# A change to a kernel

A Trainium2 kernel in raw Bass. Each change is traced through the code before it is run; then its result is given, and at the end why.

## The inputs

From the reference program:

~~~python
D_MODEL = 1024
BATCH = 1
SEQ = 128
DEPTH = 2
DEC_BATCH = 1
DEC_SEQ = 256
PAST_LEN = 128
GRID_W = 64
EPS = 1e-6
CONV_CH = 512
CONV_WIDTH = 31
N_Q_HEADS = 8
N_KV_HEADS = 2
Q_PER_KV = N_Q_HEADS // N_KV_HEADS
HEAD_DIM = 128
Q_BLOCK = 128
ROPE_THETA = 10000.0
ATTN_WIDTH = N_Q_HEADS * HEAD_DIM
KV_WIDTH = N_KV_HEADS * HEAD_DIM
IN0_WIDTH = 2 * CONV_CH + ATTN_WIDTH + 2 * KV_WIDTH
OUT0_WIDTH = CONV_CH + ATTN_WIDTH
SPLIT0 = [CONV_CH, 2 * CONV_CH, 2 * CONV_CH + ATTN_WIDTH, 2 * CONV_CH + ATTN_WIDTH + KV_WIDTH]
RET_HEADS = 8
RET_DK = 128
RET_DV = 256
RET_CHUNK = 128
RET_QK_WIDTH = RET_HEADS * RET_DK
RET_V_WIDTH = RET_HEADS * RET_DV
IN1_WIDTH = 2 * RET_QK_WIDTH + 3 * RET_V_WIDTH
SPLIT1 = [RET_QK_WIDTH, 2 * RET_QK_WIDTH, 2 * RET_QK_WIDTH + RET_V_WIDTH, 2 * RET_QK_WIDTH + 2 * RET_V_WIDTH]
N_GROUPS = 4
EXPERTS_PER_GROUP = 4
N_EXPERTS = N_GROUPS * EXPERTS_PER_GROUP
EXPERT_FF = 512
TOP_K = 2
~~~

The reference program's inputs, by name, type and shape:

~~~text
x_prompt: float32 [1, 128, 1024]
x_sample: float32 [1, 256, 1024]
cache_k0: float32 [1, 2, 128, 128]
cache_v0: float32 [1, 2, 128, 128]
state_ret_fwd1: float32 [1, 8, 128, 256]
state_ret_bwd1: float32 [1, 8, 128, 256]
c: float32 [1, 1024]
c_ctx: float32 [1024]
norm_mix_g0: float32 [1024]
mod_w0: float32 [1024, 6144]
mod_b0: float32 [6144]
in_w0: float32 [1024, 2560]
conv_w0: float32 [31, 512]
conv_b0: float32 [512]
conv_norm_g0: float32 [512]
conv_norm_b0: float32 [512]
q_norm_g0: float32 [128]
k_norm_g0: float32 [128]
out_w0: float32 [1536, 1024]
norm_ffn_g0: float32 [1024]
moe_grp_w0: float32 [1024, 4]
moe_grp_b0: float32 [4]
moe_rtr_w0: float32 [4, 1024, 4]
moe_rtr_b0: float32 [4, 4]
moe_w_gate0: float32 [16, 1024, 512]
moe_w_up0: float32 [16, 1024, 512]
moe_w_down0: float32 [16, 512, 1024]
norm_mix_g1: float32 [1024]
mod_w1: float32 [1024, 6144]
mod_b1: float32 [6144]
in_w1: float32 [1024, 8192]
ret_decay_fwd1: float32 [8]
ret_decay_bwd1: float32 [8]
out_w1: float32 [2048, 1024]
norm_ffn_g1: float32 [1024]
moe_grp_w1: float32 [1024, 4]
moe_grp_b1: float32 [4]
moe_rtr_w1: float32 [4, 1024, 4]
moe_rtr_b1: float32 [4, 4]
moe_w_gate1: float32 [16, 1024, 512]
moe_w_up1: float32 [16, 1024, 512]
moe_w_down1: float32 [16, 512, 1024]
final_norm_g: float32 [1024]
~~~

## The kernel

This version passes the check below. Parts that the changes do not touch are left out, as marked.

~~~python
from contextlib import ExitStack
import numpy as np
import concourse.bass as bass
from concourse import mybir
F32 = mybir.dt.float32
I32 = mybir.dt.int32
U32 = mybir.dt.uint32
ALU = mybir.AluOpType
ACT = mybir.ActivationFunctionType
AX = mybir.AxisListType.X
P = 128
D = 1024
KD = D // P
TT = 3
NT = TT * P
SLOT = 4096
NRING = 6
NSLOT = 8
# ... lines 19 to 23 left out
MODW, MODS = 2048, 4
# ... lines 25 to 33 left out
NG, EG, NE = 4, 4, 16
PAIRS = NE // 2
FF = 512
CAP = 64
OVC = CAP // 2
OVS = (NT - CAP) // OVC
MORE = 10
DIRECT = PAIRS - 2
# ... lines 42 to 74 left out
RET = plan_retention()
# ... lines 76 to 79 left out
def plan_taps():
    left, order, prior = {}, [], None
    for n in range(3 * TAPS):
# ... lines 83 to 86 left out
        order.append((b, left[b]))
        left[b] += 1
        prior = b
    return order
# ... lines 91 to 102 stand in the diff
            STREAM.append((kind, layer, c))
            PLACE.append(slots[i % len(slots)])
# ... lines 105 to 109 left out
    done = {key: max(n for n, k in enumerate(use) if k == key) for key in first}
    held = [None] * 5
    for key in first:
# ... lines 113 to 119 stand in the diff
        if key and key not in seen:
# ... lines 121 to 127 stand in the diff
BEFORE = [max([j for j in range(i) if PLACE[j] == PLACE[i]], default=None) for i in range(len(STREAM))]
JOBS = {}
# ... lines 130 to 145 left out
STEPS = ((5, 4, 1), (9, 4, 5))
# ... lines 147 to 155 left out
PAIR_NO = {st: n for n, st in enumerate(STEPS1)}
# ... lines 157 to 165 left out
UNTIL = {e: n for n, e in enumerate(SHARED)}
# ... lines 167 to 172 left out
def backbone_kernel(nc, x_in, cst, par, fgain, cache_k, cache_v, st_in, mod_w, in_w, out_w, w_gate,
                    w_up, w_down, y_out, new_k, new_v, st_out):
    with ExitStack() as ctx:
        def sb(name, shape, dt=F32):
            return ctx.enter_context(nc.sbuf_tensor(name, shape, dt))[:]
        def sem(name):
            return ctx.enter_context(nc.semaphore(name))
# ... lines 180 to 183 left out
        gate_row = sb("gate_row", [P, 2, D])
        C = sb("C", [P, C_ALL])
        V = sb("V", [P, V_ALL])
        cond = sb("cond", [P, KD, 32])
        modc = sb("modc", [P, 2, 48, 2])
        gain = sb("gain", [P, 4, KD, 2])
        stat = sb("stat", [P, 64])
        counts = sb("counts", [P, PAIRS], I32)
        idx = sb("idx", [P, PAIRS], U32)
        idx2 = sb("idx2", [P, 2, TT], U32)
        brow = sb("brow", [P, PAIRS], I32)
        AREA = LOW + 2 * SLOT
        area = sb("area", [P, AREA])
        ident, ones = C[:, C_ID:C_ID + P], C[:, C_ONE:C_ONE + P]
# ... lines 198 to 204 stand in the diff
            o = LOW + (i - NRING) * SLOT
            return area[:, o:o + SLOT]
# ... lines 207 to 223 left out
        h, G, hid, hidT = m(TT, D), m(2, D), m(FF), m(4, P)
# ... lines 225 to 229 left out
        xn = h
        parts = ysb[:, 0:NT].rearrange("p (a b) -> p a b", a=TT)
        diag_f = G.rearrange("p a b -> p (a b)").rearrange("p (c k j) -> p c k j", c=2, k=KD)
        hc = cutter((hT.rearrange("p a b -> p (a b)"), KD * NT))
        gT, gT_ov, y_ov = hc(KD, P), hc(KD, P), hc(D)
        over = y_ov[:, 0:TT * NE * OVS].rearrange("p (a b) -> p a b", b=OVS)
        more = y_ov[:, 512:512 + PAIRS * OVS].rearrange("p (a b) -> p a b", b=OVS)
        tri = y_ov[:, 640:640 + PAIRS * PAIRS].rearrange("p (a b) -> p a b", b=PAIRS)
        gT_few = gT_ov.rearrange("p a b -> p (a b)")[:, NT:NT + KD * UROWS].rearrange("p (a b) -> p a b", a=KD)
        selT = gT_ov.rearrange("p a b -> p (a b)")[:, 0:NT].rearrange("p (a b) -> p a b", a=TT)
# ... lines 240 to 246 stand in the diff
        vv = a0(4, KH, HD)
        kT = a0(KH, 4, P)
        kc = a0(KH, HD)
        qT, ctap = a0(QH, NT), a0(2, CVN)
        oT = slot(5)[:, 0:QH * NT].rearrange("p (a b) -> p a b", a=QH)
        diag_0 = slot(5)[:, 0:2 * D].rearrange("p (c k j) -> p c k j", c=2, k=KD)
        tm = tmp2.rearrange("p a b c -> p (a b c)")
        squares = slot(5)[:, 2 * D:2 * D + 4 * HD]
        qk_cos, qk_sin = (slot(5)[:, 3 * D + 512 * i:3 * D + 512 * i + 512].rearrange("p (a t n) -> p a t n", a=2, t=2)
                          for i in range(2))
        sig = tm[:, 0:CB * NT].rearrange("p (a b) -> p a b", a=CB)
# ... lines 258 to 269 left out
        v1.append(s7(TT, 512))
# ... lines 271 to 274 left out
        sg1.append(a1(2, TT, 512))
        mixT, mix, stout, rtmp = a1(4, NT), a1(TT, DV), a1(2, DV), a1(2, 512)
        qtok = yr.rearrange("p a b c -> p a (b c)")
        smask_v = smask.rearrange("p a b c -> p (a b c)").rearrange("p (a b) -> p a b", a=TT)
# ... lines 279 to 285 stand in the diff
            "sumsq", "rms", "xn_ready", "xnT_mm", "hT_dve", "hT_act", "x_ready"))
        diag_ready, gate_mm, gate_copied, proj_mm, out_slot, out_mm, out_add = map(sem, (
            "diag_ready", "gate_mm", "gate_copied", "proj_mm", "out_slot", "out_mm", "out_add"))
        sig_done, glu_done, qk_copied, qk_sq, qk_rms, qk_ready, qkT_mm, qkT_copied = map(sem, (
            "sig_done", "glu_done", "qk_copied", "qk_sq", "qk_rms", "qk_ready", "qkT_mm", "qkT_copied"))
        s_mm, s_max, exp_done, pr_ready, prT_mm, prT_copied, o_mm, o_copied, kv_out = map(sem, (
            "s_mm", "s_max", "exp_done", "pr_ready", "prT_mm", "prT_copied", "o_mm", "o_copied", "kv_out"))
        pad_zero, conv_pool, conv_dve, ln_mm, ln_var, ln_std, z_ready, zT_mm, aT_ready = map(sem, (
            "pad_zero", "conv_pool", "conv_dve", "ln_mm", "ln_var", "ln_std", "z_ready", "zT_mm", "aT_ready"))
        router_part, router_copied = sem("router_part"), sem("router_copied")
        router_mm, route_d, route_e, mem_ready, rank_mm, counts_ready, hback_mm, h_copied = map(sem, (
            "router_mm", "route_d", "route_e", "mem_ready", "rank_mm", "counts_ready", "hback_mm", "h_copied"))
        sel_ready, idx_mm, idx_ready, h_stored, gath_mm, gath_copied, egate_mm, eup_mm, silu_done, hid_ready = map(sem, (
            "sel_ready", "idx_mm", "idx_ready", "h_stored", "gath_mm", "gath_copied", "egate_mm", "eup_mm", "silu_done",
            "hid_ready"))
        hidT_mm, hidT_copied, down_mm, y_copied, pair_stored, rows_ready, y1_scaled = map(sem, (
            "hidT_mm", "hidT_copied", "down_mm", "y_copied", "pair_stored", "rows_ready", "y1_scaled"))
        early_ready = sem("early_ready")
        qk_inv = sem("qk_inv")
        hsum_ready, term_ready, prod_mm, sums_done = map(sem, ("hsum_ready", "term_ready", "prod_mm", "sums_done"))
        prod_copied = sem("prod_copied")
        yd_filled, combined, selw_ready, selT_mm, selT_copied, y_gated, scat_mm, x_added = map(sem, (
            "yd_filled", "combined", "selw_ready", "selT_mm", "selT_copied", "y_gated", "scat_mm", "x_added"))
        g_loaded = [sem("g_loaded0"), sem("g_loaded1")]
        y1_back, y2_back = ([sem(f"y{i}_back{t}") for t in range(TT)] for i in (1, 2))
        expert_free = [sem("gate_free"), sem("up_free"), sem("down_free")]
        ov_pe, ov_act, ov_dve, ov_key, ov_stored = map(sem, ("ov_pe", "ov_act", "ov_dve", "ov_key", "ov_stored"))
        ov_picks = sem("ov_picks")
        dec_ready, mask_exp, mask_ready, job_copied, rope_done, turn_mm, turn_copied = map(sem, (
            "dec_ready", "mask_exp", "mask_ready", "job_copied", "rope_done", "turn_mm", "turn_copied"))
        kd_ready, rA_mm, smask_ready, st1_ready, rB_mm, yr_ready, yr_sq, yr_rms, mix_ready = map(sem, (
            "kd_ready", "rA_mm", "smask_ready", "st1_ready", "rB_mm", "yr_ready", "yr_sq", "yr_rms", "mix_ready"))
        mixT_mm, mixT_copied, stout_ready, state_out = map(sem, ("mixT_mm", "mixT_copied", "stout_ready", "state_out"))
        st_loaded = [sem("st_loaded0"), sem("st_loaded1")]
        y_ready, y_stored, fg_loaded = sem("y_ready"), sem("y_stored"), sem("fg_loaded")
        dve_chain, pool_chain = sem("dve_chain"), sem("pool_chain")
        def target(step):
            part = int(step[1])
            dst = sg1[part % 2][:, "fb".index(step[0]), :, :] if step[0] in "fb" else {
                "q": qtok, "k": ktok, "v": v1[part % 2]}[step[0]]
            return dst.rearrange("p a b -> p (a b)")
        def need(eng, s, value):
            if not isinstance(value, int) or value > 0:
                eng.wait_ge(s, value)
        def cols(t):
            return slice(t * P, (t + 1) * P)
# ... lines 332 to 338 stand in the diff
            return slot(PLACE[i]).rearrange("p (k n) -> p k n", n=MODW if kind == "mod" else D if wide else 512)
        def released(eng, i):
            kind, l, c = STREAM[i]
            if kind == "mod":
                eng.wait_ge(mod_mm, 12 * l + c + 1)
            elif kind == "in":
                eng.wait_ge(proj_mm, JOBS[(l, c, CB - 1 if l == 0 and c < 2 else TT - 1)])
            elif kind == "out" and l == 0:
                s = [1, 2, 0].index(c)
                eng.wait_ge(out_slot if s < 2 else out_mm, s + 1 if s < 2 else 6)
            elif kind == "out":
                eng.wait_ge(out_mm, 6 + OUT_NO[("out", c, 5)])
            else:
                eng.wait_ge(expert_free[c % 6 // 2], PAIRS * l + c // 6 + 1)
        block = ctx.enter_context(nc.Block())
        @block.sync
        def _(sp):
            def fill(i, src):
                sp.dma_start(slot(PLACE[i]), src).then_inc(ring_loaded[PLACE[i]], 16)
# ... lines 358 to 360 left out
            def expert(l, c):
                return (w_gate, w_up, w_down)[c % 6 // 2][l][c // 6 * 2 + c % 2]
            def kept(l, k):
                if l == 0 and k == 5:
                    sp.wait_ge(out_slot, 2)
                elif l == 0 and k > 5:
                    sp.wait_ge(o_mm, 2 * TT)
                    sp.wait_ge(kv_out, 64)
                    sp.wait_ge(conv_pool, 1)
                elif l == 1 and k == SUMS:
                    sp.wait_ge(proj_mm, LAST_JOB)
                    sp.wait_ge(sums_done, 6 * len(STEPS1) - 4)
                elif l == 1 and k == 4:
                    sp.wait_ge(mix_ready, 6)
                    sp.wait_ge(rB_mm, TT * 6)
                elif l == 1 and k == 6:
                    sp.wait_ge(rA_mm, 3 * RH)
                    sp.wait_ge(smask_ready, RH)
                    sp.wait_ge(kd_ready, RH)
                elif l == 1 and k > 4:
                    sp.wait_ge(rB_mm, TT * RH)
                    sp.wait_ge(yr_sq, RH)
            sp.dma_start(V[:, :], par).then_inc(par_loaded, 16)
            sp.dma_start(C[:, :], cst).then_inc(par_loaded, 16)
            for i, (kind, l, c) in enumerate(STREAM):
                if i == 2:
                    for t in range(TT):
                        sp.dma_start(x[:, t, :], x_in[t * P:(t + 1) * P, :]).then_inc(x_loaded[t], 16)
                if kind != "moe":
# ... lines 390 to 392 left out
                    elif kind == "in":
                        src = in_w[l][c if l == 0 else STEP_CHUNK[c[0]] + int(c[1])]
                    else:
                        src = out_w[l][c]
                    if PLACE[i] == TERMS and l == 1 and kind == "out":
# ... lines 398 to 404 stand in the diff
            sp.wait_ge(expert_free[2], 2 * PAIRS - 1)
            sp.dma_start(fg, fgain).then_inc(fg_loaded, 16)
            for t in range(TT):
                sp.wait_ge(y_ready, t + 1)
                sp.dma_start(y_out[t * P:(t + 1) * P, :], h[:, t, :]).then_inc(y_stored, 16)
            sp.wait_ge(y_stored, 16 * TT)
        @block.tensor
        def _(pe):
# ... lines 413 to 419 left out
            def modulation(l, chunks):
                for c in chunks:
                    g, part = 3 * l + c // MODS, c % MODS
# ... lines 423 to 436 left out
            def norm_turn(s):
                if s == 1:
                    pe.wait_ge(x_ready, TT)
# ... lines 440 to 582 left out
            def experts(l):
# ... lines 584 to 612 left out
                pe.wait_ge(h_copied, 6 * l + 6)
                base = PAIRS * l
# ... lines 615 to 621 stand in the diff
                        mm = pe.matmul(PS[:, 7, p:p + 1], sel_ov[:, t, :], C[:, C_TOK + t:C_TOK + t + 1],
                                       start=t == 0, stop=t == TT - 1)
                    mm.then_inc(idx_mm, 1)
                def turn_tokens(p):
                    pe.wait_ge(g_loaded[p - DIRECT], 16 * (l + 1))
                    for half in range(2):
                        for i in range(4):
                            k = 4 * half + i
                            mm = pe.transpose(PS[:, 2 + half, i * P:(i + 1) * P], G[:, p - DIRECT, k * P:(k + 1) * P], ident)
                        mm.then_inc(gath_mm, 1)
                def up(j, g, W):
# ... lines 633 to 639 stand in the diff
                        mm = pe.transpose(PS[:, 4, i * P:(i + 1) * P], hid[:, i * P:(i + 1) * P], ident)
                    return mm
                def down(half, W):
# ... lines 643 to 649 stand in the diff
                        k = 4 * half + i
                        for t in range(TT):
# ... lines 652 to 662 left out
                def up_few(j, W):
                    for k in range(KD):
                        for half in range(2):
# ... lines 666 to 672 stand in the diff
                        for half in range(2):
# ... lines 674 to 680 stand in the diff
                    for k in range(KD):
                        for t in range(TT):
                            mm = pe.matmul(PS[:, 2, k * UROWS:(k + 1) * UROWS], h[:, t, k * P:(k + 1) * P],
                                           sel_ov[:, t, 0:UROWS], start=t == 0, stop=t == TT - 1)
                    mm.then_inc(ov_pe, 1)
                    pe.wait_ge(ov_act, b + 1)
                    if p >= DIRECT:
                        pe.wait_ge(x_added, 6 * (2 * l + p - DIRECT) + 6)
                    up_few(0, W[0:2]).then_inc(ov_pe, 1)
                    up_few(1, W[2:4]).then_inc(ov_pe, 1)
                    if p >= DIRECT:
                        pe.wait_ge(ov_dve, c + 1)
                        turn_picks(sel_ov).then_inc(ov_pe, 1)
                    pe.wait_ge(ov_dve, c + (1 if p < DIRECT else 2))
                    for i in range(2):
                        mm = pe.transpose(PS[:, 4, i * P:(i + 1) * P], hid[:, i * P:(i + 1) * P], ident)
                    mm.then_inc(ov_pe, 1)
                    pe.wait_ge(ov_act, b + 3)
                    down_few(W[4:6]).then_inc(ov_pe, 1)
                    if p >= DIRECT:
                        for t, bank in FEW_BACK:
                            pe.wait_ge(ov_dve, c + (3 if t else 4))
# ... lines 703 to 706 left out
                            if t:
                                mm.then_inc(ov_pe, 1)
                        mm.then_inc(ov_pe, 1)
                def pair(p):
                    g, direct = base + p, p >= DIRECT
                    a, b, c, _, e = unit_counts(l, p)
# ... lines 713 to 719 stand in the diff
                    W += [here(6 * p + 2), here(6 * p + 3)]
                    up(1, gT, W[2:4]).then_inc(eup_mm, 1)
                    if p + 1 < DIRECT:
                        pe.wait_ge(sel_ready, DIRECT * l + p + 2)
                        gather(0, sel).then_inc(gath_mm, 1)
                        gather(1, sel).then_inc(gath_mm, 1)
                    elif p + 1 < PAIRS:
                        turn_tokens(p + 1)
                    if direct:
                        need(pe, x_added, 6 * d)
                        need(pe, ov_dve, c)
# ... lines 731 to 734 left out
                    n = pe.value_load(counts[0:1, p:p + 1], min_val=0, max_val=NT)
                    pe.wait_ge(hid_ready, g + 1)
# ... lines 737 to 743 stand in the diff
                    W += [here(6 * p + 4), here(6 * p + 5)]
                    pe.wait_ge(hidT_copied, g + 1)
                    need(pe, y_copied, 2 * (DIRECT * l + min(p, DIRECT)))
                    need(pe, ov_act, b)
                    for half in range(2):
# ... lines 749 to 756 stand in the diff
                            scatter(p, n6).then_inc(scat_mm, 1)
                    with pe.If(n > CAP):
                        if p + 1 < PAIRS:
                            pe.wait_ge(gath_copied, 2 * g + 4)
                        if direct:
                            pe.wait_ge(x_added, 6 * d + 2)
# ... lines 763 to 769 stand in the diff
                                with pe.Else():
# ... lines 771 to 779 stand in the diff
                        pe.sem_inc(ov_pe, da * OVS)
                    pe.nop()
                pe.wait_ge(sel_ready, DIRECT * l + 1)
                gather(0, sel).then_inc(gath_mm, 1)
                pe.wait_ge(counts_ready, l + 1)
                gather(1, sel).then_inc(gath_mm, 1)
                for p in range(PAIRS):
# ... lines 787 to 917 left out
        def _(act):
# ... lines 919 to 925 left out
            def preload(func):
                act.activation(stat[:, 62:63], eps, func)
            def norm_stats(s, t):
                if s and t == 0:
                    preload(ACT.Sqrt)
                if s == 0:
# ... lines 932 to 938 stand in the diff
                l, shift = s // 2, 24 * (s % 2)
# ... lines 940 to 964 left out
            def gate_copies(s, banks, rows=range(4)):
                for i in rows:
                    act.wait_ge(gate_mm, 4 * s + i + 1)
                    act.activation(gate_row[:, i // 2, (i % 2) * 512:(i % 2) * 512 + 512],
                                   PS[:, banks[i % len(banks)], :], ACT.Copy).then_inc(gate_copied, 1)
            act.sem_inc(ov_stored, 16)
# ... lines 971 to 986 left out
            for n in range(3 * TT):
# ... lines 988 to 993 left out
                for i in range(len(heads)):
                    a = act.activation(squares[:, i * HD:(i + 1) * HD], PS[:, n % 3, i * HD:(i + 1) * HD], ACT.Square,
                                       accum_out=stat[:, r + 8 + i:r + 9 + i])
# ... lines 997 to 1058 left out
            def experts(l):
# ... lines 1060 to 1071 left out
                base = PAIRS * l
# ... lines 1073 to 1083 left out
                def unit(p, a, b, at, stored, n, bound):
# ... lines 1085 to 1088 left out
                    with act.If(n < bound):
                        act.sem_inc(expert_free[0], 1)
                        act.wait_ge(ov_pe, a + 3)
                        act.sem_inc(expert_free[1], 1)
                    act.wait_ge(ov_pe, a + 4)
                    if p >= DIRECT:
                        act.activation(selT.rearrange("p a b -> p (a b)"), PS[:, 7, 0:NT], ACT.Copy)
                        act.wait_ge(ov_pe, a + 5)
                    act.activation(hidT[:, 0:2, :].rearrange("p a b -> p (a b)"), PS[:, 4, 0:HALF], ACT.Copy).then_inc(ov_act, 1)
                    if p < DIRECT:
                        act.wait_ge(ov_pe, a + 5)
                        act.wait_ge(ov_stored, stored)
                        act.activation(y_ov[:, 0:512], PS[:, 5, :], ACT.Copy).then_inc(ov_act, 1)
                        act.wait_ge(ov_act, b + 4)
                        for half in range(2):
                            act.dma_start(yd[bass.ds(at, UROWS), half * 512:half * 512 + 512],
                                          y_ov[64 * half:64 * half + UROWS, 0:512]).then_inc(ov_stored, 16)
                    else:
                        act.wait_ge(ov_pe, a + 6)
                        act.sem_inc(ov_act, 1)
# ... lines 1109 to 1111 left out
                def pair(p):
                    g, direct = base + p, p >= DIRECT
                    a, b, c, o, _ = unit_counts(l, p)
                    da, db, dc = STEPS[direct]
# ... lines 1116 to 1122 left out
                    with act.If(n < CAP + 1):
                        act.sem_inc(expert_free[0], 1)
                        act.wait_ge(eup_mm, g + 1)
                        act.sem_inc(expert_free[1], 1)
                    if p + 1 < PAIRS:
                        gathered(p + 1)
                    if direct:
                        act.wait_ge(selT_mm, d + 1)
# ... lines 1131 to 1137 stand in the diff
                        act.wait_ge(down_mm, 2 * g + 2)
                    else:
# ... lines 1140 to 1147 left out
                        at = act.value_load(brow[0:1, p:p + 1], min_val=0, max_val=YROWS - P)
                        act.wait_ge(ov_stored, 32 * o + 16)
# ... lines 1150 to 1156 stand in the diff
                                         u * OVC + CAP + OVC + 1)
                                with act.Else():
                                    act.wait_ge(ov_act, u * db + b)
                                    act.sem_inc(ov_act, db)
                                    if not direct:
# ... lines 1162 to 1173 stand in the diff
                        need(act, ov_act, b)
                        act.sem_inc(ov_act, db * OVS)
                        if not direct:
                            act.wait_ge(ov_stored, 32 * o + 16)
                            act.sem_inc(ov_stored, 32 * OVS)
# ... lines 1179 to 1181 left out
                for p in range(PAIRS):
# ... lines 1183 to 1188 left out
            def copy_products(a):
                n, part = PAIR_NO[a], int(a[1])
# ... lines 1191 to 1220 left out
            for ev in RET:
# ... lines 1222 to 1228 left out
                elif kind == "job" and ev in COPY_NO:
                    act.wait_ge(proj_mm, JOBS[(1, a, b)])
                    bank, part = UNTIL[ev] % 3, int(a[1])
# ... lines 1232 to 1237 left out
                    dst = {"q": qtok, "k": ktok, "v": v1[part % 2]}.get(a[0])
                    if a[0] in "fb":
                        dst = sg1[part % 2][:, "fb".index(a[0]), :, :]
# ... lines 1241 to 1262 left out
                elif kind == "B":
# ... lines 1264 to 1266 left out
                    for t in range(TT):
                        for d in range(2):
                            out = (spare if a == RH - 1 else mix, smask_v)[d][:, t, :]
                            i = act.activation(out, yr[:, t, d, :], ACT.Square,
                                               accum_out=stat[:, 16 + 2 * t + d:17 + 2 * t + d])
                    i.then_inc(yr_sq, 1)
                    act.wait_ge(yr_sq, a + 1)
                    act.activation(stat[:, 24:30], stat[:, 16:22], ACT.Sqrt, bias=eps, scale=1.0 / DV).then_inc(yr_rms, 1)
# ... lines 1275 to 1295 left out
        def _(pool):
# ... lines 1297 to 1310 left out
            def experts(l):
                base = PAIRS * l
                for t in range(TT):
# ... lines 1314 to 1319 stand in the diff
                                            ).then_inc(g_loaded[p - DIRECT], 16)
                pool.wait_ge(rows_ready, l + 1)
                pool.wait_ge(yd_filled, 16 * MORE)
                pool.wait_ge(pair_stored, 16 * DIRECT * (l + 1))
                pool.wait_ge(ov_stored, 32 * OVS * DIRECT * (l + 1) + 16)
# ... lines 1325 to 1331 stand in the diff
            for i in range(MORE):
                pool.dma_start(yd[(DIRECT + i) * P:(DIRECT + i + 1) * P, :], C[:, 0:D]).then_inc(yd_filled, 16)
# ... lines 1334 to 1352 left out
        def _(dve):
# ... lines 1354 to 1413 left out
            def gate_diag(s, chunks=range(2)):
                l, piece = s // 2, 16 + 24 * (s % 2)
                for c in chunks:
                    dve.tensor_tensor(diags[s][:, c, :, :], ident.unsqueeze(1).to_broadcast([P, KD, P]),
                                      modc[:, l, piece:piece + KD, c].unsqueeze(2).to_broadcast([P, KD, P]),
                                      ALU.mult).then_inc(diag_ready, 1)
# ... lines 1420 to 1433 left out
            last = [None] * 3
# ... lines 1435 to 1512 left out
            for t in range(TT):
                dve.wait_ge(ln_mm, t + 1)
                link(dve.bn_stats(stat[:, 16:22], PS[:, 6 + t % 2, :]))
                dve.bn_aggr(stat[:, 56:58], stat[:, 16:22]).then_inc(ln_var, 1)
                dve.wait_ge(ln_std, t + 1)
                link(dve.reciprocal(stat[:, 60:61], stat[:, 58 + t % 2:59 + t % 2]))
                dve.tensor_scalar(z[:, t, :], PS[:, 6 + t % 2, :], stat[:, 56:57], stat[:, 60:61],
                                  ALU.subtract, ALU.mult).then_inc(z_ready, 1)
            dve.wait_ge(gate_copied, 4)
            for i in range(6):
# ... lines 1523 to 1529 stand in the diff
                    i.then_inc(x_ready, 1)
                else:
                    mark(i)
            def experts(l):
# ... lines 1534 to 1575 left out
                base = PAIRS * l
                def picks(p, dst):
                    keys = key[:, :, 2 * p:2 * p + 2].unsqueeze(3).to_broadcast([P, TT, 2, CAP])
                    places = iota_cap.unsqueeze(1).unsqueeze(1).to_broadcast([P, TT, 2, CAP])
# ... lines 1580 to 1654 left out
                def pair(p):
                    g, direct, last = base + p, p >= DIRECT, p == PAIRS - 1
                    a, b, c, _, e = unit_counts(l, p)
                    d = 2 * l + p - DIRECT
                    da, db, dc = STEPS[direct]
                    n = dve.value_load(counts[0:1, p:p + 1], min_val=0, max_val=NT)
                    if DIRECT <= p + 3 < PAIRS:
                        picks(p + 3, sel_ov).then_inc(early_ready, 1)
                    if p + 1 <= DIRECT:
                        dve.wait_ge(gath_mm, 2 * g + 2)
                        if p + 1 < DIRECT:
                            picks(p + 1, sel).then_inc(sel_ready, 1)
# ... lines 1667 to 1689 stand in the diff
                    if direct:
                        dve.wait_ge(down_mm, 2 * g + 1)
# ... lines 1692 to 1695 left out
                    def unit(a, b, c):
                        if direct:
                            dve.wait_ge(ov_pe, a + 1)
                            weighted_few(p).then_inc(ov_dve, 1)
                        dve.wait_ge(ov_act, b + 2)
                        dve.wait_ge(ov_pe, a + 3)
                        dve.tensor_tensor(hid[:, 0:HALF], sgate[:, 0:HALF], PS[:, 1, 0:HALF], ALU.mult).then_inc(ov_dve, 1)
                        if direct:
                            dve.wait_ge(ov_pe, a + 6)
                            for k in (1, 0):
# ... lines 1706 to 1709 left out
                                i.then_inc(ov_dve, 1)
                            for n3, (t, bank) in enumerate(FEW_BACK):
                                dve.wait_ge(ov_pe, a + 7 + n3)
                                i = dve.tensor_tensor(x[:, t, :], x[:, t, :],
                                                      PS[:, bank:bank + 2, :].rearrange("p a b -> p (a b)"), ALU.add)
                            i.then_inc(ov_dve, 1)
                            dve.wait_ge(ov_dve, c + 5)
                    with dve.If(n > CAP):
                        need(dve, ov_pe, a)
                        more_picks(p, e + 1, CAP)
                        if direct:
                            for n6 in range(2 * TT):
                                dve.wait_ge(scat_mm, 6 * d + n6 + 1)
                                add(p, n6).then_inc(x_added, 1)
# ... lines 1724 to 1730 stand in the diff
                                    more_picks(p, u + e + 2, OVC)
                                with dve.Else():
                                    dve.wait_ge(ov_dve, u * dc + c)
                                    dve.sem_inc(ov_dve, dc)
                                    dve.wait_ge(ov_picks, u + e + 1)
# ... lines 1736 to 1747 stand in the diff
                    with dve.Else():
                        if direct:
                            for n6 in range(2 * TT):
                                dve.wait_ge(scat_mm, 6 * d + n6 + 1)
                                add(p, n6).then_inc(x_added, 1)
                                if last and BACK[n6][1]:
                                    dve.wait_ge(x_added, 6 * d + n6 + 1)
                                    dve.sem_inc(x_ready, 1)
                        need(dve, ov_dve, c)
                        dve.sem_inc(ov_dve, dc * OVS)
                        need(dve, ov_picks, e)
                        dve.sem_inc(ov_picks, OVS + 1)
                        need(dve, ov_key, e)
                        dve.sem_inc(ov_key, OVS + 1)
# ... lines 1762 to 1789 left out
            def pair_sums(a, b):
# ... lines 1791 to 1804 left out
                dst = target(a)
                middle, last = dst[:, 512 + HALF:1024 + HALF], dst[:, 1024 + HALF:1536]
# ... lines 1807 to 1826 left out
            order = list(RET)
# ... lines 1828 to 1969 left out
        return nc.dram_tensor(name, shape, _mybir.dt.from_np(_np.dtype("float32")), kind="ExternalOutput").ap()
# ... lines 1971 to 1989 left out
~~~

## The check

Each version is built for the chip and then run in the instruction-level simulator with its race detector on. The run must end, and the outputs must be finite and agree with the reference within bounds. A version can fail by a data race, a semaphore race, a deadlock, NaN or inf, wrong values, a read of memory that it has not written, or a refusal by the build. The simulator fills memory that was never written with NaN and refuses most reads of bytes that still belong to an earlier tile. The race detector takes semaphore waits and drains, with what follows from them, as order. Queue order serves between TensorE's matmuls and transposes, except in the row-tile case below; on another engine it does not order a compute instruction's write after an earlier compute instruction's read, whatever the distance. It also counts as data races, when nothing orders them, two engines on one PSUM bank and 32-partition quadrant, reads included; two matmuls from different row tiles of one tiling mode into one bank and quadrant; and two Pool instructions in which different Q7 cores both read or both write the same 16 partitions, the cores being counted from each operand's start partition. A wait on an engine's compute instruction covers its earlier compute instructions. Most reads of SBUF or PSUM bytes last written under another tensor's name are refused, padding included.

## Change 1, to the kernel above

~~~diff
--- before.py
+++ after.py
@@ -91,12 +91,19 @@
 TAP_ORDER = plan_taps()
 STREAM, PLACE = [], []
 MOE_SLOTS = ((2, 3, 6, 7, 4, 0, 5, 1), (4, 6, 2, 0, 5, 7, 3, 1))
+APART = NSLOT
 LANDING = 6 * DIRECT - 2
 TERMS, SUMS = 1, 2
 HALF = 256
 def moe_slots(order):
     n = len(order)
-    return [order[(c if c < LANDING + n else c + 1) % n] for c in range(6 * PAIRS)]
+    return [order[(c if c < LANDING + n else c + 1) % n] for c in range(6 * PAIRS - 1)]
+def put_moe(layer):
+    places = dict(zip(range(1, 6 * PAIRS), moe_slots(MOE_SLOTS[layer])))
+    places[0] = APART
+    for c in [*range(1, NSLOT + 1), 0, *range(NSLOT + 1, 6 * PAIRS)]:
+        STREAM.append(("moe", layer, c))
+        PLACE.append(places[c])
 def plan_stream():
     def put(kind, layer, chunks, slots):
         for i, c in enumerate(chunks):
@@ -113,7 +120,7 @@
         i = min(range(5), key=lambda i: -1 if held[i] is None else done[held[i]])
         held[i] = key
         put(key[0], key[1], [key[2]], [i])
-    put("moe", 0, range(6 * PAIRS), moe_slots(MOE_SLOTS[0]))
+    put_moe(0)
     seen = []
     for kind, step, _ in RET:
         key = ("in", 1, step) if kind == "job" else ("out", 1, step) if kind == "out" else None
@@ -121,7 +128,7 @@
             seen.append(key)
     for n, (kind, layer, c) in enumerate(seen):
         put(kind, layer, [c], [TERMS if n == len(seen) - 1 else (3, 0)[n % 2]])
-    put("moe", 1, range(6 * PAIRS), moe_slots(MOE_SLOTS[1]))
+    put_moe(1)
 plan_stream()
 INDEX = {key: i for i, key in enumerate(STREAM)}
 USES = [sum(PLACE[j] == PLACE[i] for j in range(i)) for i in range(len(STREAM))]
@@ -198,7 +205,6 @@
         eps = C[:, C_EPS:C_EPS + 1]
         iota_cap = C[:, C_IOTA:C_IOTA + CAP]
         iota4 = C[:, C_IOTA4:C_IOTA4 + 4]
-        junk = gate_row[:, 0, :]
         def slot(i):
             if i < NRING:
                 return ring[:, i * SLOT:(i + 1) * SLOT]
@@ -240,7 +246,7 @@
         ygate = [ysb, y_ov]
         back = [slot(MOE_SLOTS[l][LANDING % NSLOT]).rearrange("p (a b) -> p a b", a=4) for l in range(2)]
         y1, y2 = ([[back[l][:, c, :], back[l][:, 2 + c, :], G[:, c, :]] for l in range(2)] for c in range(2))
-        fg = slot(MOE_SLOTS[1][1])[:, 0:D]
+        fg = slot(MOE_SLOTS[1][0])[:, 0:D]
         a0 = cutter((area, AREA))
         apad, cv, tmp2 = a0(CB, APAD), a0(CB, CVN), a0(2, HQK, HD)
         modrow, qk = a0(2, 512), a0(TT, HQK, HD)
@@ -279,7 +285,7 @@
         diag_1 = sg1[1].rearrange("p a b c -> p (a b c)")[:, 0:2 * D].rearrange("p (c k j) -> p c k j", c=2, k=KD)
         diags = [diag_0, diag_f, diag_1, diag_f]
         par_loaded, x_loaded, cache_loaded = sem("par_loaded"), [sem(f"x_loaded{t}") for t in range(TT)], sem("cache_loaded")
-        ring_loaded = [sem(f"ring_loaded{i}") for i in range(NSLOT)]
+        ring_loaded = [sem(f"ring_loaded{i}") for i in range(NSLOT + 1)]
         cond_ready, mod_mm, mod_copied, mod_col_mm, mod_ready, gain_ready = map(sem, (
             "cond_ready", "mod_mm", "mod_copied", "mod_col_mm", "mod_ready", "gain_ready"))
         sumsq, rms, xn_ready, xnT_mm, hT_dve, hT_act, x_ready = map(sem, (
@@ -332,7 +338,7 @@
         def cnd(t):
             return 0 if t == 0 else 1
         def arrived(eng, i):
-            eng.wait_ge(ring_loaded[PLACE[i]], 16 * (USES[i] + 1))
+            eng.wait_ge(ring_loaded[PLACE[i]], (32 if PLACE[i] == APART else 16) * (USES[i] + 1))
         def wslot(i):
             kind, _, c = STREAM[i]
             wide = kind == "out" or (kind == "moe" and c % 6 >= 4)
@@ -398,7 +404,13 @@
                         sp.wait_ge(proj_mm, LAST_JOB)
                     fill(i, src)
                 else:
-                    if c < NSLOT:
+                    if c == 0:
+                        sp.wait_ge(x_ready, TT * (2 * l + 1))
+                        for half, dst in enumerate((gate_row, G)):
+                            sp.dma_start(dst.rearrange("p a b -> p (a b)"), expert(l, c)[:, half * 2 * D:(half + 1) * 2 * D]
+                                         ).then_inc(ring_loaded[APART], 16)
+                        continue
+                    if c <= NSLOT:
                         kept(l, PLACE[i])
                     free(i)
                     fill(i, expert(l, c))
@@ -615,7 +627,10 @@
                 def here(c):
                     i = INDEX[("moe", l, c)]
                     arrived(pe, i)
-                    return wslot(i)
+                    if PLACE[i] == APART:
+                        return [v.rearrange("p a b -> p (a b)")[:, 512 * k:512 * k + 512] for v in (gate_row, G) for k in range(4)]
+                    w = wslot(i)
+                    return [w[:, k, :] for k in range(4 if c % 6 >= 4 else KD)]
                 def token_rows(p):
                     pe.wait_ge(early_ready, 2 * l + p - DIRECT + 1)
                     for t in range(TT):
@@ -633,7 +648,7 @@
                     for k in range(KD):
                         for e in range(2):
                             mm = pe.matmul(PS[64 * e:64 * e + 64, j, :], g[:, k, 64 * e:64 * e + 64],
-                                           W[e][:, k, :], start=k == 0, stop=k == KD - 1)
+                                           W[e][k], start=k == 0, stop=k == KD - 1)
                     return mm
                 def hid_turn():
                     for i in range(4):
@@ -643,7 +658,7 @@
                     for k in range(4):
                         for e in range(2):
                             mm = pe.matmul(PS[64 * e:64 * e + 64, 5 + half, :], hidT[:, k, 64 * e:64 * e + 64],
-                                           W[e][:, k, half * 512:half * 512 + 512], start=k == 0, stop=k == 3)
+                                           W[e][k][:, half * 512:half * 512 + 512], start=k == 0, stop=k == 3)
                     return mm
                 def gather(half, pick):
                     for i in range(4):
@@ -666,7 +681,7 @@
                             for e in range(2):
                                 o = 64 * half + OVC * e
                                 mm = pe.matmul(PS[o:o + OVC, j, 0:HALF], gT_few[:, k, OVC * e:OVC * e + OVC],
-                                               W[e][:, k, half * HALF:half * HALF + HALF], start=k == 0, stop=k == KD - 1)
+                                               W[e][k][:, half * HALF:half * HALF + HALF], start=k == 0, stop=k == KD - 1)
                     return mm
                 def down_few(W):
                     for k in range(4):
@@ -674,7 +689,7 @@
                             for e in range(2):
                                 o = 64 * half + OVC * e
                                 mm = pe.matmul(PS[o:o + OVC, 5, :], hidT[:, k % 2, 64 * (k // 2) + OVC * e:64 * (k // 2) + OVC * e + OVC],
-                                               W[e][:, k, half * 512:half * 512 + 512], start=k == 0, stop=k == 3)
+                                               W[e][k][:, half * 512:half * 512 + 512], start=k == 0, stop=k == 3)
                     return mm
                 def unit(p, a, b, c, e, W):
                     pe.wait_ge(ov_picks, e + 1)
@@ -713,7 +728,7 @@
                     da, db, dc = STEPS[direct]
                     d = 2 * l + p - DIRECT
                     pe.wait_ge(gath_copied, 2 * g + 2)
-                    if p == DIRECT + 1:
+                    if p == 2:
                         pe.wait_ge(gate_copied, 4 * s + 4)
                     W = [here(6 * p), here(6 * p + 1)]
                     up(0, gT, W).then_inc(egate_mm, 1)
@@ -737,7 +752,7 @@
                     hid_turn().then_inc(hidT_mm, 1)
                     if DIRECT <= p + 3 < PAIRS:
                         token_rows(p + 3)
-                    if p == DIRECT:
+                    if p == 1:
                         gate_rows(s, (0, 1, 2, 3), [0])
                         pe.wait_ge(gath_copied, 2 * g + 4)
                         gate_rows(s, (0, 1, 2, 3), [1])
@@ -749,8 +764,6 @@
                         down(half, W[4:6]).then_inc(down_mm, 1)
                     if direct:
                         pe.wait_ge(selT_copied, d + 1)
-                        if p == DIRECT:
-                            pe.wait_ge(gate_copied, 4 * s + 4)
                         for n6 in range(2 * TT):
                             if n6 < 3 or n6 == 4:
                                 pe.wait_ge(y_gated, 4 * d + (1, 2, 3, 0, 4)[n6])
@@ -763,7 +776,10 @@
                         else:
                             pe.wait_ge(y_copied, 2 * (DIRECT * l + p) + 2)
                         unit(p, a, b, c, e, W)
-                        with pe.If(n > CAP + OVC):
+                        with pe.If(n < CAP + OVC + 1):
+                            pe.wait_ge(ov_pe, a + da)
+                            pe.sem_inc(ov_pe, da * (OVS - 1))
+                        with pe.Else():
                             with pe.Fori(1, OVS) as u:
                                 with pe.If(n > u * OVC + CAP):
                                     unit(p, u * da + a, u * db + b, u * dc + c, u + e, W)
@@ -771,9 +787,6 @@
                                     pe.wait_ge(ov_pe, u * da + a)
                                     pe.sem_inc(ov_pe, da)
                                 pe.nop()
-                        with pe.Else():
-                            pe.wait_ge(ov_pe, a + da)
-                            pe.sem_inc(ov_pe, da * (OVS - 1))
                         pe.nop()
                     with pe.Else():
                         need(pe, ov_pe, a)
@@ -932,7 +945,7 @@
                     act.wait_ge(x_loaded[t], 16)
                 else:
                     act.wait_ge(x_ready, TT * (s - 1) + t + 1)
-                act.activation(junk, x[:, t, :], ACT.Square, accum_out=stat[:, t:t + 1]).then_inc(sumsq, 1)
+                act.activation(xn[:, t, :], x[:, t, :], ACT.Square, accum_out=stat[:, t:t + 1]).then_inc(sumsq, 1)
                 act.wait_ge(sumsq, TT * s + t + 1)
                 act.activation(stat[:, 4 + t:5 + t], stat[:, t:t + 1], ACT.Sqrt, bias=eps, scale=1.0 / D).then_inc(rms, 1)
             def norm_evac(s, t):
@@ -1131,7 +1144,7 @@
                         act.activation(selT.rearrange("p a b -> p (a b)"), PS[:, 7, 0:NT], ACT.Copy).then_inc(selT_copied, 1)
                     act.wait_ge(hidT_mm, g + 1)
                     act.activation(hidT.rearrange("p a b -> p (a b)"), PS[:, 4, :], ACT.Copy).then_inc(hidT_copied, 1)
-                    if p == DIRECT:
+                    if p == 1:
                         gate_copies(s, (0, 1, 2, 3))
                     at = 0
                     if direct:
@@ -1150,7 +1163,13 @@
                         store(ysb, at, pair_stored)
                     with act.If(n > CAP):
                         unit(p, a, b, at + P, 32 * o + 16, n, CAP + OVC + 1)
-                        with act.If(n > CAP + OVC):
+                        with act.If(n < CAP + OVC + 1):
+                            act.wait_ge(ov_act, b + db)
+                            act.sem_inc(ov_act, db * (OVS - 1))
+                            if not direct:
+                                act.wait_ge(ov_stored, 32 * o + 48)
+                                act.sem_inc(ov_stored, 32 * (OVS - 1))
+                        with act.Else():
                             with act.Fori(1, OVS) as u:
                                 with act.If(n > u * OVC + CAP):
                                     unit(p, u * da + a, u * db + b, at + u * UROWS + P, u * 32 + 32 * o + 16, n,
@@ -1162,12 +1181,6 @@
                                         act.wait_ge(ov_stored, u * 32 + 32 * o + 16)
                                         act.sem_inc(ov_stored, 32)
                                 act.nop()
-                        with act.Else():
-                            act.wait_ge(ov_act, b + db)
-                            act.sem_inc(ov_act, db * (OVS - 1))
-                            if not direct:
-                                act.wait_ge(ov_stored, 32 * o + 48)
-                                act.sem_inc(ov_stored, 32 * (OVS - 1))
                         act.sem_inc(expert_free[2], 1)
                     with act.Else():
                         act.sem_inc(expert_free[2], 1)
@@ -1314,6 +1327,7 @@
                     pool.wait_ge(h_copied, 6 * l + 2 * t + 2)
                     pool.dma_start(hd[l][t * P:(t + 1) * P, :], h[:, t, :]).then_inc(h_stored, 16)
                 pool.wait_ge(h_stored, 16 * TT * (l + 1))
+                pool.wait_ge(gate_copied, 8 * l + 8)
                 for p in range(DIRECT, PAIRS):
                     pool.wait_ge(idx_ready, 2 * l + p - DIRECT + 1)
                     pool.indirect_dma_start(G[:, p - DIRECT, :], None, hd[l], bass.IndirectOffsetOnAxis(idx[:, p:p + 1], 0)
@@ -1325,7 +1339,7 @@
                 pool.wait_ge(expert_free[2], base + DIRECT)
                 for t in range(TT):
                     if t == 2:
-                        pool.wait_ge(gate_copied, 8 * l + 8)
+                        pool.wait_ge(gath_mm, 2 * (base + PAIRS))
                     for dst, c, landed in ((y1, 0, y1_back), (y2, 1, y2_back)):
                         pool.indirect_dma_start(dst[l][t], None, yd[0:YROWS, :], bass.IndirectOffsetOnAxis(idx2[:, c, t:t + 1], 0)
                                                 ).then_inc(landed[t], 16)
@@ -1523,7 +1537,8 @@
                 t, half = i // 2, i % 2
                 s = slice(half * 512, half * 512 + 512)
                 dve.wait_ge(out_mm, i + 1)
-                part = tm[:, (i % 5) * 512:(i % 5) * 512 + 512]
+                o = (0, 1, 2, 3, 4, 2)[i] * 512
+                part = tm[:, o:o + 512]
                 link(dve.tensor_tensor(part, PS[:, i, :], gate_row[:, cnd(t), s], ALU.mult))
                 i = dve.tensor_tensor(x[:, t, s], x[:, t, s], part, ALU.add)
                 if half:
@@ -1667,23 +1682,21 @@
                         else:
                             link(picks(p + 1, sel))
                             weighted(p + 1, sel).then_inc(selw_ready, 1)
-                    elif p == DIRECT:
-                        dve.wait_ge(gath_mm, 2 * g + 2)
-                        gate_diag(s, [0])
-                    else:
+                    elif last:
                         dve.wait_ge(selT_mm, d)
                         link(picks(p, sel))
                         weighted(p, sel).then_inc(selw_ready, 1)
                         for t in range(TT):
                             back_to_x(t)
+                    if p == 1:
+                        dve.wait_ge(expert_free[0], base + 1)
+                        gate_diag(s)
                     dve.wait_ge(silu_done, g + 1)
                     dve.wait_ge(eup_mm, g + 1)
                     dve.tensor_tensor(hid, sgate, PS[:, 1, :], ALU.mult).then_inc(hid_ready, 1)
                     if DIRECT <= p + 3 < PAIRS:
                         token_rows(p + 3)
                     if p == DIRECT:
-                        dve.wait_ge(gath_mm, 2 * g + 4)
-                        gate_diag(s, [1])
                         dve.wait_ge(gate_copied, 4 * s + 4)
                         dve.wait_ge(pair_stored, 16 * DIRECT * (l + 1))
                         dve.wait_ge(ov_stored, 32 * OVS * DIRECT * (l + 1) + 16)
@@ -1724,7 +1737,13 @@
                             dve.wait_ge(x_added, 6 * d + 6)
                         unit(a, b, c)
                         more_picks(p, e + 2, OVC)
-                        with dve.If(n > CAP + OVC):
+                        with dve.If(n < CAP + OVC + 1):
+                            dve.wait_ge(ov_dve, c + dc)
+                            dve.sem_inc(ov_dve, dc * (OVS - 1))
+                            dve.wait_ge(ov_picks, e + 2)
+                            dve.sem_inc(ov_picks, OVS - 1)
+                            dve.sem_inc(ov_key, OVS - 1)
+                        with dve.Else():
                             with dve.Fori(1, OVS) as u:
                                 with dve.If(n > u * OVC + CAP):
                                     unit(u * da + a, u * db + b, u * dc + c)
@@ -1736,12 +1755,6 @@
                                     dve.sem_inc(ov_picks, 1)
                                     dve.sem_inc(ov_key, 1)
                                 dve.nop()
-                        with dve.Else():
-                            dve.wait_ge(ov_dve, c + dc)
-                            dve.sem_inc(ov_dve, dc * (OVS - 1))
-                            dve.wait_ge(ov_picks, e + 2)
-                            dve.sem_inc(ov_picks, OVS - 1)
-                            dve.sem_inc(ov_key, OVS - 1)
                         dve.nop()
                         if last:
                             dve.sem_inc(x_ready, TT)
~~~

### Trace

1. Hunks in order.
- Stream: chunk 0 of each expert layer leaves the eight slots (`places[0] = APART`, 8) and is queued after chunks 1..8. The other 47 chunks get `moe_slots`.
- `junk` is removed, and `fg` moves to order entry 0.
- One more `ring_loaded` semaphore. `arrived` expects 32 per use for APART.
- SP loads chunk 0 into `gate_row` and `G`.
- `here` returns lists of k slices, and the users of `W` follow.
- PE gate rows, ACT gate copies and DVE `gate_diag` move from p == 6 to p == 1. The `gate_copied` wait moves to p == 2.
- Overflow `If`/`Else` arms are swapped on three engines.
- Squares go to `xn`.
- Pool waits on `gate_copied` before the gathers, and on `gath_mm` before t == 2.
- The sixth `part` block becomes 2.

2. Slots by hand. `LANDING` is 34 and n is 8. Chunk c has index c-1. Indices 0..41 take order[idx%8]; index 42 takes order[3], and 43..46 take order[4..7]. Entry 2 is last used at index 34, chunk 35, a down matrix of pair 5. Pool's `expert_free[2]` wait of base+6 covers it, so `back` is free. Index 42 follows index 35 on entry 3, and `BEFORE` tracks that. Entry 0 is last used at index 40, chunk 41, a down matrix of pair 6. SP waits for 2*PAIRS-1 = 15, meaning pairs 0..6 of layer 1, before loading `fg`. That closes.

3. Can SP block for ever at chunk 0? It waits `x_ready` 3 (l=0) or 9 (l=1). `x_ready` rises by 3 per sublayer, and the output weights it depends on are earlier in the stream. Chunks 1..8 wait only for mixer events and, in layer 1, also for layer 0's `expert_free` counts. Chunk 9 reuses entry 0 after `expert_free[0]` for pair 0, which needs chunks 0 and 1, both issued earlier. There is no cycle.

4. Arrival counts. Two DMAs of 16 each give 32 in layer 0 and 64 in layer 1, with USES 0 and 1. Could a partial landing meet the wait? Only the full sum reaches 32, and layer 1's increments come after `x_ready` 9, so no other increment fills in. The Trainium skill's DMA page requires the whole count for landed data; this wait has it.

5. Shapes. `gate_row` is [P,2,1024], or 2048 columns, and G is the same. Each half of the 4096-column source fills one. `here` gives four 512-column views from each, eight in all, so `W[e][k]` runs k = 0..7 in order. Down chunks give four views of 1024 columns, sliced at `half * 512`. `up`, `up_few`, `down` and `down_few` are all converted. `wslot` is not reached for APART in `here`.

6. Who else touches `gate_row` when SP writes? DVE reads it in the output add. `x_ready` rides on the last add, whose linked product is already waited for, so three per sublayer cover all reads. The ACT squares would have overwritten weights, but they now go to `xn`. The next writer is `gate_copies` at p == 1; it waits `gate_mm`, issued by PE after all pair 0 matmuls, overflow included.

7. G. At load its bytes may still be mixer scratch. In layer 0, SP has already passed `o_mm`, `kv_out` and `conv_pool` through slots 6 and 7, and `x_ready` covers the DVE. In layer 1, `mix_ready`, `rB_mm`, `rA_mm`, `yr_sq` and others have been waited for. The exact overlap with `stout` and its outgoing DMA depends on left-out layout lines.

8. DVE at p == 1 rewrites G after `expert_free[0]` >= base+1. ACT raises it after its waits for pair 0's gate product, or after the last overflow unit. DVE's own pair 0 unit precedes this wait in program order, so no deadlock arises.

9. Pool's gather into G waits `gate_copied` 8l+8 = 4s+4, so `gate_rows` has finished reading `diag_f`. For t == 2, `gath_mm` 2*(base+8) covers both `turn_tokens`, since each pair adds 2. This closes the G chain.

10. PSUM at p == 1. PE writes gate rows after `hid_ready`, so banks 0 and 1 have been read by ACT and DVE. `gath_copied` 2g+4 precedes the second group, so the gathered tokens have left banks 2 and 3. Pair 2 waits `gate_copied` before `up`. Does an overflow of pair 1 hit banks 0..2 while ACT copies? PE first waits `y_copied` 2*(6l+1)+2; ACT's pair issues the gate copies before its y section. The y copies themselves are in left-out lines; if they are ACT's, the wait covers the gate copies.

11. Removed waits at p == 6. The old `gath_copied` wait also preceded the scatters there. Now the scatter waits `selT_copied`, which ACT raises after `gathered(p + 1)` in program order; a wait on an engine's compute instruction covers its earlier compute instructions, so banks 2 and 3 are drained. The removed DVE `gath_mm` waits guarded only the diagonal writes into G. `last` still takes the old `else` work for p == 7.

12. Squares into `xn`. For s = 1, ACT may write row t while DVE still adds later rows using `tm`. After row 1, i = 4 and 5 use blocks 4 and 2, where i = 5 formerly used block 0. Is block 2 free at i = 5? The links at i = 3 and 4 wait past the add of i = 2. DVE's own write of `xn` comes after `rms`, so it is ordered. For s = 2 the h readers of the experts are behind `x_ready`. For s = 3 the overlap of `xn` with `mixT` or `rtmp` lies in left-out lines.

13. Swapped arms. `n < CAP+OVC+1` is the exact complement of `n > CAP+OVC`. Each arm keeps its counts (OVS-1 skipped units) on PE, ACT and DVE alike, so the semaphore totals are unchanged.

14. Weighing. No printed line yields a failure. The riskiest new access is the load of chunk 0 into G and `gate_row`, closed by `sp.wait_ge(x_ready, TT * (2 * l + 1))` and, at the far end, `dve.wait_ge(expert_free[0], base + 1)`. Next is the early `xn` write over mixer scratch, whose layout is partly unseen; a data race there is the main residual risk. The forecast is a pass.

Verdict before the run: it passes the check (chance of passing: 75 in 100).

### Result

The version passed the check. It also gave the right result on a Trainium2 chip.

## Why change 1 passed

A near version failed with a data race:

~~~text
RaceCondition: Single-core race (core 0)
WRITE(area) without proper synchronization with prior op READ(area) which is PE instruction #1219, but this WRITE is only synchronized with PE instructions through #1186. The current op is SDMA packets on SWDGE queue 0 (qPoolDynamic) engines 0,1,2,3,4,5,6,7,8,9,10,11,12,13,14,15 (#20 on engine 0).
Prior Instruction I-3552 :  PE Matmult wait:S[g_loaded1]>=16 out=[dt.float32@PS_set+1024:[[4096, 128], [1, 128]]] in=[dt.float32@C_set:[[1623, 128], [1, 128]], dt.float32@area_set+5872:[[17292, 128], [1, 128]]] start_tensor_calc=True stop_tensor_calc=True is_transpose=True tile_size=(128, 128) tile_position=(0, 0) 
[cut]
~~~

From that version to this one:

~~~diff
--- before.py
+++ after.py
@@ -93,5 +93,5 @@
 MOE_SLOTS = ((2, 3, 6, 7, 4, 0, 5, 1), (4, 6, 2, 0, 5, 7, 3, 1))
 APART = NSLOT
-LANDING = 6 * DIRECT - 3
+LANDING = 6 * DIRECT - 2
 TERMS, SUMS = 1, 2
 HALF = 256
@@ -1339,4 +1339,6 @@
                 pool.wait_ge(expert_free[2], base + DIRECT)
                 for t in range(TT):
+                    if t == 2:
+                        pool.wait_ge(gath_mm, 2 * (base + PAIRS))
                     for dst, c, landed in ((y1, 0, y1_back), (y2, 1, y2_back)):
                         pool.indirect_dma_start(dst[l][t], None, yd[0:YROWS, :], bass.IndirectOffsetOnAxis(idx2[:, c, t:t + 1], 0)
~~~

The version holds because Pool's last gathers into `G` wait for the readers of `G`. At `t == 2`, `y1` and `y2` land in `G[:, c, :]`, which hold the gathered tokens that `turn_tokens` reads for pairs 6 and 7. The line `pool.wait_ge(gath_mm, 2 * (base + PAIRS))` covers all eight pairs, 16 counts per layer, so both `turn_tokens` calls are complete.

The near version lacks that wait. Its message names a PE transpose, #1219 (I-3552), waiting `S[g_loaded1]>=16`: the first transpose of `turn_tokens(7)`, reading `G[:, 1, ...]`. The writer is an SWDGE transfer on `qPoolDynamic`; its instruction is not named, but it is likely the `y2` gather at `t == 2`. Pool was ordered only through PE #1186, likely by `expert_free[2]` at `base + DIRECT`, which speaks of pairs 0 to 5. The near version also differs in `LANDING`, which moves `back` and slot places, not `G`.

In the kernel before the change, `dve.wait_ge(gath_mm, 2 * g + 4)` at `p == DIRECT` equals `2 * (base + 8)`; it held `gate_diag(s, [1])`, hence `gate_copied`, hence Pool's `gate_copied` wait. Moving gate work to `p == 1` broke that chain. The rule, that the DMA write needs a wait covering the read, comes from the message and the stated check.

The trace in hindsight. Step 9 decided it: its `gath_mm` count, two per pair for eight pairs, is right.

Step 11 is false in "guarded only the diagonal writes into G": `2 * g + 4` at pair 6 is `2 * (base + 8)`, and through `gate_copied` it also held Pool's `t == 2` gathers.

Step 8 is false in "or after the last overflow unit": `act.sem_inc(expert_free[0], 1)` stands inside that unit, before `act.wait_ge(ov_pe, a + 3)`. The order of DVE behind its own pair 0 still holds.

Steps 6 and 12 rest on the left-out `link`, step 10 on left-out y copies, steps 7 and 12 on the left-out layout. The simulator run found no race there for these inputs; the chip run gave right results.

To carry over. When work that carries a semaphore moves earlier, recount every wait on that semaphore for reads it covered only by transitivity, and check that a DMA into a reused buffer still waits for that buffer's last reader.
